# A change to a kernel

A Trainium2 kernel in raw Bass. Each change is traced through the code before it is run; then its result is given, and at the end why.

## The inputs

From the reference program:

~~~python
D_MODEL = 1024
BATCH = 1
SEQ = 256
DEPTH = 2
MEM_LEN = 256
D_FF = 2816
LN_EPS = 1e-5
RMS_EPS = 1e-6
ROPE_THETA = 10000.0
DEEPNORM_ALPHA = (2 * DEPTH) ** 0.25
DEEPNORM_BETA = (8 * DEPTH) ** -0.25
Q_BLOCK = 128
NEG_INF = -1e30
N_BRANCHES = 4
GMLP_CHUNK = 128
GMLP_GROUPS = 4
GMLP_WIDTH = 512
GMLP_GROUP_DIM = GMLP_WIDTH // GMLP_GROUPS
CONV_WIDTH = 512
CONV_K = 3
MLA_HEADS = 8
MLA_Q_RANK = 256
MLA_KV_RANK = 128
MLA_NOPE = 64
MLA_ROPE = 32
MLA_V = 64
NSA_HEADS = 8
NSA_KV_GROUPS = 2
NSA_HPG = NSA_HEADS // NSA_KV_GROUPS
NSA_DIM = 64
NSA_KV_WIDTH = NSA_KV_GROUPS * NSA_DIM
CMP_BLOCK = 32
CMP_STRIDE = 16
SLC_BLOCK = 64
SLC_TOPK = 8
WINDOW = 512
XATTN_HEADS = 4
XATTN_DIM = 128
IN_SPLITS = (GMLP_WIDTH, GMLP_WIDTH,
             CONV_WIDTH, CONV_WIDTH, CONV_WIDTH,
             MLA_Q_RANK, MLA_KV_RANK, MLA_ROPE,
             NSA_HEADS * NSA_DIM) + (NSA_KV_WIDTH,) * 6 + (NSA_HEADS * 3,) + (D_MODEL,) * N_BRANCHES
IN_WIDTH = sum(IN_SPLITS)
def setup_inputs(seed=0):
    out = dict(first_inputs(seed))
    for name, value in second_inputs(seed + 1).items():
        if name != "x":
            out[name + "_2"] = value
    return out
def setup_inputs(seed=0):
    import zlib
    import numpy as np
    out = dict(_drawn_inputs(seed))
    spreads = {}
    factors = {'b_in': 5.232,
     'gmlp_ln_g': 8.0,
     'gmlp_ln_b': 8.0,
     'gmlp_bs': 8.0,
     'mla_qnorm_g': 8.0,
     'mla_kvnorm_g': 8.0,
     'nsa_pe_k': 25.384,
     'nsa_pe_v': 8.0,
     'ple_norm_2': 14.339,
     'gla_gate_bias_2': 3.507,
     'gla_head_norm_2': 3.908,
     'lru_conv_b_2': 3.083,
     'lru_ba_2': 64.0,
     'lru_bx_2': 42.167,
     'hgrn_lb_logits_2': 8.0,
     'hgrn_head_norm_2': 2.842}
    for name, (base, spread) in spreads.items():
        noise = np.random.default_rng([zlib.crc32(name.encode()), seed]).standard_normal(out[name].shape)
        drawn = base * np.exp(spread * noise) if base else spread * noise
        out[name] = __import__('jax').numpy.asarray(drawn.astype(out[name].dtype))
    for name, factor in factors.items():
        out[name] = (out[name] * factor).astype(out[name].dtype)
    return out
~~~

## The kernel

This version passes the check below. Parts that the changes do not touch are left out, as marked.

~~~python
from contextlib import ExitStack
import numpy as np
import concourse.bass as bass
from concourse import mybir
P = 128
F32 = mybir.dt.float32
F32R = mybir.dt.float32r
BF16 = mybir.dt.bfloat16
ACT = mybir.ActivationFunctionType
ALU = mybir.AluOpType
AX = mybir.AxisListType
D = 1024
T = 256
DC = D // P
TT = T // P
FF = 2816
FC = FF // P
DEPTH = 2
ALPHA = float((2 * DEPTH) ** 0.25)
LN_EPS, RMS_EPS = 1e-5, 1e-6
N_CMP, CMP = 15, 16
NEG = -1e30
Z_QL, Z_KVL, Z_V, Z_KC, Z_VC, Z_MISC, Z_KS, Z_KW, Z_VS, Z_VW, Z_Q = 0, 2, 3, 7, 8, 9, 10, 11, 12, 13, 14
Z_CC, Z_CH, Z_CB, Z_U, Z_N = 18, 22, 26, 30, 34
Z_UP, UP_CHUNKS = 21, 14
Z_GATES = 4 * DC
# ... lines 27 to 29 left out
RING = 4
# ... lines 31 to 47 left out
    ffn = 3 * FC
    first = (2 * ffn + Z_N + 3 + Z_GATES + 4 * 4 + DC
             + 4 + 4 + 4 + 4)
# ... lines 51 to 77 left out
def tables():
# ... lines 79 to 117 left out
    after = (p[None] > p[:, None]) * NEG
# ... lines 119 to 122 left out
class Tally:
    def __init__(self):
        self.n, self.it, self.per = {}, None, {}
# ... lines 126 to 128 left out
    def up(self, key, k=1):
        self.n[key] = self.n.get(key, 0) + k
        return self.value(key)
    def enter(self, it, per):
        self.it, self.per, self.start = it, per, dict(self.n)
    def leave(self, trips):
        for key, k in self.per.items():
            grown = self.n.get(key, 0) - self.start.get(key, 0)
            assert grown == k, (key, grown, k)
            self.n[key] = self.start.get(key, 0) + k * trips
        grown = {k for k in self.n if self.n[k] != self.start.get(k, 0)}
        assert grown <= set(self.per), grown - set(self.per)
        self.it, self.per = None, {}
def build_program(nc, stream, small, table, masks, mix_w, mix_b, wcmp, x_in, mem_in, p_in, out):
# ... lines 143 to 146 left out
    with ctx:
        def sb(name, shape, dt=F32):
            return ctx.enter_context(nc.sbuf_tensor(name, shape, dt))
        def sem(name):
            return ctx.enter_context(nc.semaphore(name))
        raw = sb("raw", [P, RAW, 1024])
# ... lines 153 to 160 stand in the diff
        G = sb("G", [P, 2, DC, T])
        BH = sb("BH", [P, DC, T], F32R)
        BL = sb("BL", [P, DC, T], F32R)
# ... lines 164 to 175 left out
        S2 = sb("S2", [P, 512])
        S3 = sb("S3", [P, 512])
        S4 = sb("S4", [P, 512])
        EPS = sb("EPS", [P, 3])
# ... lines 180 to 185 left out
        KC = sb("KC", [P, 2, CMP])
        VCs = sb("VCs", [CMP, P])
        VCB = sb("VCB", [P, 4, P])
# ... lines 189 to 194 stand in the diff
        hi_done, lo_done, block_begun = sem("hi_done"), sem("lo_done"), sem("block_begun")
# ... lines 196 to 201 stand in the diff
        lam_abs, gate_abs, gate_ln, cum_ready, cum_exp, k_decayed = (sem("lam_abs"), sem("gate_abs"), sem("gate_ln"),
                                                                     sem("cum_ready"), sem("cum_exp"), sem("k_decayed"))
        lconv_done, lconv_hi, lconv_split = sem("lconv_done"), sem("lconv_hi"), sem("lconv_split")
        lru_arg, lru_a, lru_var, lru_sqrt = sem("lru_arg"), sem("lru_a"), sem("lru_var"), sem("lru_sqrt")
        gelu_arg, gelu_tanh, tanh_done = sem("gelu_arg"), sem("gelu_tanh"), sem("tanh_done")
        f_bounded, f_logged, states_done = sem("f_bounded"), sem("f_logged"), sem("states_done")
        o_squared, o_rstd = sem("o_squared"), sem("o_rstd")
        outs_scaled, outs_hi, outs_split = sem("outs_scaled"), sem("outs_hi"), sem("outs_split")
        act_step, dve_step = sem("act_step"), sem("dve_step")
        dve_act, dve_pe, act_dve, act_pe = sem("dve_act"), sem("dve_pe"), sem("act_dve"), sem("act_pe")
        scores_ready, pt_ready, o_ready, o_taken, y_ready = (sem("scores_ready"), sem("pt_ready"), sem("o_ready"),
                                                             sem("o_taken"), sem("y_ready"))
        out_stored, pool_const = sem("out_stored"), sem("pool_const")
        aside_ready, aside_taken = sem("aside_ready"), [sem(f"aside_taken{i}") for i in range(4)]
        lat_sq, lat_rstd, lat_scaled, lat_hi, lat_split = (sem("lat_sq"), sem("lat_rstd"), sem("lat_scaled"), sem("lat_hi"),
                                                           sem("lat_split"))
# ... lines 218 to 223 left out
        def col(name, i=0, k=1):
            a = cols[name][0]
            return SM[:, a + i:a + i + k]
# ... lines 227 to 229 left out
        ONES, IDF = tab("ones"), tab("ident")
# ... lines 231 to 238 left out
        HH, HL = BH, BL
        EB = M
        HID = W8
# ... lines 242 to 247 left out
        def nsa_unit(u):
# ... lines 249 to 251 left out
            return dict(q=Z[s, Z_Q + c, :], k=Z[s, k, :], v=lambda kt: VSW[:, 2 * br + kt, s], row=64 * g, width=64, c=c,
                        first=False, last=u % 4 == 3, opens=u % 4 == 0, gate=3 * (4 * g + c) + 1 + br, scale=0.125, full=False)
# ... lines 254 to 259 left out
        def _(sp):
# ... lines 261 to 277 left out
        def _(pool):
# ... lines 279 to 295 left out
        def _(pe):
            t = Tally()
            t.n.update(block=0, chunk=0)
            def claim():
                m = t.n["chunk"]
                t.up("chunk")
                b = m % RING
                if m >= RING:
                    pe.wait_ge(bank_taken[b], t.value(("round", b)))
                t.up(("round", b))
                return R[:, b, :]
# ... lines 307 to 310 left out
            def three(o, w, hi, lo, start, stop, begins=False, end=None):
                i = pe.matmul(o, wh[w], hi, start=start, stop=False, skip_group_check=True)
                if begins:
                    i.then_inc(block_begun, 1)
                pe.matmul(o, wh[w], lo, start=False, stop=False, skip_group_check=True)
# ... lines 316 to 322 stand in the diff
                    for k in range(k_tiles):
# ... lines 324 to 332 stand in the diff
                    outs.append(claim())
                for k in range(DC):
# ... lines 335 to 347 stand in the diff
                o = [claim(), claim()]
                for b in range(tiles // per):
                    s = weights()
                    for kk in range(per):
                        k = b * per + kk
                        for tt in range(TT):
# ... lines 354 to 361 left out
                            if last:
                                i.then_inc(chunk_ready, 1)
                    if between is not None:
                        between(b)
            def from_dve(k=1):
                pe.wait_ge(dve_pe, t.up(dve_pe, k))
            def from_act(k=1):
                pe.wait_ge(act_pe, t.up(act_pe, k))
            def taken(m):
                pe.wait_ge(bank_taken[m % RING], m // RING + 1)
            def split_ready(k):
# ... lines 373 to 381 left out
            def need(s, k=1):
                pe.wait_ge(s, t.up(s, k))
# ... lines 384 to 395 stand in the diff
                    for c in range(DC):
# ... lines 397 to 403 stand in the diff
                        up_pair()
                        down(j)
                    t.leave((FC - 2) // 4)
# ... lines 407 to 409 left out
            def stats(n, wait):
                o = claim()
                for c in range(n[0]):
                    wait(c)
                    i = pe.matmul(o[:, 0:T], ONES, n[1](c), start=c == 0, stop=c == n[0] - 1, skip_group_check=True)
                i.then_inc(chunk_ready, 1)
            def norm(n, src, mean, wait=None, centring=None, scaling=None):
                if mean:
                    stats((n, src), wait)
                if centring is not None:
                    centring()
                stats((n, lambda c: W8[:, c, :]), lambda c: from_act())
                if scaling is not None:
                    scaling()
            def scores(u, a):
                S = Y[:, u % 2, :]
                if a["full"]:
                    for tt in range(TT):
                        i = pe.matmul(S[:, tt * T:tt * T + T], a["q"][:, tt * P:tt * P + P], a["k"], start=True, stop=True,
                                      skip_group_check=True)
# ... lines 430 to 444 left out
            def values(u, a):
# ... lines 446 to 455 left out
                lo = 0 if a["full"] else P
# ... lines 457 to 699 left out
            def hgrn():
# ... lines 701 to 714 left out
                def outer(j):
                    copied_of("hgrn", f"kt{j}")
                    kv = [spare(f"kv{j}a"), spare(f"kv{j}b")]
                    for m in range(2):
                        for h in range(2):
                            for r in range(2):
                                a, w, k = slice(64 * r, 64 * r + 64), (2 * m + h) * P, (2 * m + h) * P
                                v = (2 * j + h) * P
                                i = pe.matmul(kv[r][:, w:w + P], KT[a, j, k:k + P], V[a, m, v:v + P], start=True, stop=True,
                                              skip_group_check=True)
                                if m == 1 and h == 1:
                                    i.then_inc(aside_ready, 1)
                def read(j):
# ... lines 728 to 730 left out
                    for h in range(2):
                        for n in range(4):
                            a, w = (2 * n + h) * P, h * T + n * 64
                            i = pe.matmul(o[:, w:w + 64], S[:, a:a + P], Z[:, 2 * j + h, n * 64:n * 64 + 64], start=True, stop=True,
                                          skip_group_check=True)
# ... lines 736 to 781 left out
                first = t.n["chunk"]
                together(3, BH, BL, piece_ready)
                for _ in range(DC - 3):
                    dense(BH, BL)
# ... lines 786 to 792 stand in the diff
                norm(DC, xs, True, lambda c: from_dve())
                first = mixer(l)
                from_dve()
                dense(BH, BL)
                def mem_keys():
                    dense(BH, BL)
                    dense(BH, BL)
                def mem_values():
                    dense(BH, BL)
# ... lines 802 to 819 stand in the diff
                        dense(BH[:, 2:4, :], BL[:, 2:4, :], k_tiles=2)
                norm(DC, None, False, scaling=project)
                together(2, XH, XL, split_ready)
# ... lines 823 to 827 left out
        def _(act):
            t = Tally()
            t.n.update(hi=0, chunk=0, begun=1)
            def split_next():
                n = t.n["hi"]
                if t.it is None and n >= NB:
                    return
                act.wait_ge(raw_landed[n % RAW], t.up(("raw", n % RAW), 16))
                if n >= SPLIT:
                    act.wait_ge(block_begun, t.up("begun"))
                t.up("hi")
                act.activation(wh[:, n % SPLIT, :], raw[:, n % RAW, :], ACT.Copy).then_inc(hi_done, 1)
            def step(i):
                i.then_inc(act_step, 1)
                act.wait_ge(act_step, t.up(act_step))
            def give_dve(i):
                i.then_inc(act_dve, 1)
                act.wait_ge(act_dve, t.up(act_dve))
            def give_pe(i):
                i.then_inc(act_pe, 1)
                act.wait_ge(act_pe, t.up(act_pe))
            def from_dve(k=1):
                act.wait_ge(dve_act, t.up(dve_act, k))
            def chunk():
                m = t.n["chunk"]
                act.wait_ge(chunk_ready, t.up("chunk"))
                t.up(("round", m % RING))
                return m, R[:, m % RING, :]
            def skip(k):
                for _ in range(k):
                    m = t.n["chunk"]
                    t.up("chunk")
                    t.up(("round", m % RING))
            def take(i, m, wait=True):
                i.then_inc(bank_taken[m % RING], 1)
                if wait:
                    act.wait_ge(bank_taken[m % RING], t.value(("round", m % RING)))
# ... lines 865 to 870 left out
            def need(s, k=1):
                act.wait_ge(s, t.up(s, k))
            def roots(stage, j, buffers):
                o = ready_of(stage, f"ss{j}")
# ... lines 875 to 885 stand in the diff
                    split_next()
# ... lines 887 to 892 stand in the diff
                        pair(j + 1)
                        split_next()
                    t.leave((FC - 2) // 4)
# ... lines 896 to 904 left out
            def norm(n, src, mean, scale, eps, bias, hi, keep=False, squared=None, made=None):
                act.preload_act_table_set("natural_log_exp_and_others")
                if mean:
                    skip(1)
                for c in range(n):
                    from_dve()
                    give_pe(act.activation(W8[:, c, :], src(c), ACT.Square))
                    if squared is not None:
                        squared(c)
                rstd(n, scale, eps)
                if not keep:
                    act.preload_act_table_set("exp_and_others")
                if hi is not None:
                    for c in range(n):
                        from_dve()
                        b = 0.0 if bias is None else bias(c)
                        give_dve(act.activation(hi[:, c, :], W8[:, c, :], ACT.Identity, bias=b))
                        if made is not None:
                            made(c)
            def softmax(u, a):
# ... lines 925 to 927 left out
                for tt in range(TT):
                    i = act.activation(PR[:, b, cuts[tt]:cuts[tt + 1]], S[:, cuts[tt]:cuts[tt + 1]], ACT.Exp, scale=a["scale"],
                                       bias=nm[:, b, tt:tt + 1], accum_out=ls[:, b, tt:tt + 1])
# ... lines 931 to 960 left out
                def up():
                    for _ in range(3):
                        split_next()
                    skip(8)
                    for j in range(4):
                        m, o = chunk()
                        act.activation(KM[0:64, 2 * j, :], o[0:64, 0:T], ACT.Copy)
                        take(act.activation(KM[64:128, 2 * j + 1, :], o[64:128, 0:T], ACT.Copy), m, wait=False)
                    for tt in range(TT):
                        m, o = chunk()
                        take(act.activation(VM[:, tt, :], o, ACT.Copy), m, wait=False)
                    o = ready("place")
                    act.activation(KM[64:128, 0:8:2, :], o[64:128, 0:T].unsqueeze(1).to_broadcast([64, 4, T]),
                                   ACT.Copy).then_inc(kv_up, 1)
                    took(act.activation(KM[0:64, 1:8:2, :], o[0:64, 0:T].unsqueeze(1).to_broadcast([64, 4, T]), ACT.Copy), "place")
# ... lines 976 to 1057 left out
            def cross():
                for tt in range(TT):
                    m, o = chunk()
                    take(act.activation(Z[:, 8 + 2 * tt:10 + 2 * tt, :].rearrange("p a t -> p (a t)"), o, ACT.Copy), m, wait=False)
# ... lines 1062 to 1069 left out
                for _ in range(4):
                    split_next()
                skip(DC)
# ... lines 1073 to 1079 stand in the diff
                    split_next()
                    plain(Z[:, z, :], scale)
                for j in range(4):
# ... lines 1083 to 1086 left out
                act.activation(BH[:, 0:4, :], Z[:, 22:26, :], ACT.Copy).then_inc(lconv_hi, 1)
# ... lines 1088 to 1091 left out
                act.activation(LC[:, 3, :], LC[:, 3, :], ACT.Ln, bias=EPS[:, 2:3]).then_inc(gate_ln, 1)
# ... lines 1093 to 1110 left out
                for j in range(8):
                    m, o = chunk()
                    take(act.activation(W8[:, j, :], o[:, 0:T], ACT.Tanh, scale=0.5, bias=LC[:, 1 + j // 4, j % 4:j % 4 + 1]), m,
                         wait=False)
# ... lines 1115 to 1135 left out
                def gate(j):
                    split_next()
                    m, o = chunk()
                    act.activation(M[:, 4 + j, :], o[:, 0:T], ACT.Tanh, scale=0.5).then_inc(tanh_done, 1)
# ... lines 1140 to 1142 left out
                act.activation(g, g, ACT.Tanh, scale=0.7978845608028654).then_inc(gelu_tanh, 1)
                for j in range(1, 4):
                    gate(j)
                piece_hi(0, flat(O[:, 0:2, :]))
                split_next()
# ... lines 1148 to 1157 stand in the diff
                def silu_part(c):
                    split_next()
                    m, o = chunk()
                    if c >= 8:
                        evicted(12 + c - 8)
                    act.activation(W8[:, c % 8, :], o[:, 0:T], ACT.Tanh, scale=0.5).then_inc(tanh_done, 1)
                def logs(b):
                    need(f_bounded)
                    v = W8[:, 4 * b:4 * b + 4, :]
                    act.activation(v, v, ACT.Ln).then_inc(f_logged, 1)
# ... lines 1168 to 1233 left out
                for c in range(16):
                    silu_part(c)
                    aside(c)
# ... lines 1237 to 1245 stand in the diff
                act.activation(IDB[:, :], IDF, ACT.Copy)
                give_pe(act.activation(CMSK[:, :, :].rearrange("p a b -> p (a b)"), Z[:, 1, P:T], ACT.Copy))
            split_next()
            for c in range(DC):
                act.wait_ge(x_landed[c // 4], 16)
                give_dve(act.activation(XH[:, c, :], X[:, c, :], ACT.Copy))
                if c == 3:
                    split_next()
# ... lines 1254 to 1263 stand in the diff
                act.dma_start(BSR, mix_b[l]).then_inc(mix_landed, 16)
                mixer(l)
# ... lines 1266 to 1290 stand in the diff
                def projected(c):
# ... lines 1292 to 1298 stand in the diff
                act.wait_ge(bank_taken[m % RING], t.value(("round", m % RING)))
                for c in range(DC):
                    split_next()
                    m, o = chunk()
# ... lines 1303 to 1308 stand in the diff
                act.dma_start(out[:, 2 * q:2 * q + 2, :], X[:, 2 * q:2 * q + 2, :]).then_inc(out_stored, 16)
            act.wait_ge(out_stored, 64)
        @block.vector
        def _(dve):
            t = Tally()
            t.n.update(chunk=0)
            def step(i):
                i.then_inc(dve_step, 1)
                dve.wait_ge(dve_step, t.up(dve_step))
            def give_act(i):
                i.then_inc(dve_act, 1)
                dve.wait_ge(dve_act, t.up(dve_act))
            def give_pe(i):
                i.then_inc(dve_pe, 1)
                dve.wait_ge(dve_pe, t.up(dve_pe))
            def from_act(k=1):
                dve.wait_ge(act_dve, t.up(act_dve, k))
            def chunk():
                m = t.n["chunk"]
                dve.wait_ge(chunk_ready, t.up("chunk"))
                t.up(("round", m % RING))
                return m, R[:, m % RING, :]
            def skip(k):
                for _ in range(k):
                    m = t.n["chunk"]
                    t.up("chunk")
                    t.up(("round", m % RING))
            def take(i, m):
                i.then_inc(bank_taken[m % RING], 1)
                dve.wait_ge(bank_taken[m % RING], t.value(("round", m % RING)))
            def taken():
# ... lines 1340 to 1365 stand in the diff
                return Y[:, n % 4, :]
            def took_of(i, stage, name):
# ... lines 1368 to 1370 left out
            def need(s, k=1):
                dve.wait_ge(s, t.up(s, k))
# ... lines 1373 to 1390 left out
                return Y[:, c // 2, (c % 2) * T:(c % 2) * T + T]
            def add_y(alpha, give):
                for c in range(DC):
# ... lines 1394 to 1406 stand in the diff
                y, v, w = S3[:, 0:width], S2[:, 0:width], S4[:, 0:width] if width > T else S4[:, T:T + width]
                take(ts_(v, o[:, 0:width], scale, eps, ALU.mult, ALU.add), m)
                step(tt_(w, y, y, ALU.mult))
                step(stt(w, w, -0.5, v, ALU.mult, ALU.mult))
                step(stt(y, w, 1.5, y, ALU.add, ALU.mult))
            def norm(n, src, mean, scale, eps, gain, bias, hi, lo, between=0, behind=0):
                if mean:
                    m, o = chunk()
                    for c in range(n):
# ... lines 1416 to 1418 left out
                        else:
                            take(i, m)
                            dve.sem_inc(dve_act, 1)
# ... lines 1422 to 1480 left out
            def mixer(l):
# ... lines 1482 to 1633 left out
                dve.sem_inc(dve_pe, 1)
# ... lines 1635 to 1642 left out
                for h in range(2):
                    v = slice(4 * h, 4 * h + 4)
                    from_act()
                    i = tt_(BL[:, v, :], G[:, 0, v, :], BH[:, v, :].bitcast(F32), ALU.subtract)
                give_pe(i)
            def cross():
# ... lines 1649 to 1655 stand in the diff
                    dve.wait_ge(bank_taken[(base + m) % RING], (base + m) // RING + 1)
                ready = lambda name: ready_of("gla", name)
                took = lambda i, name: took_of(i, "gla", name)
                lam, half_a, half_x, lam_e, gain = (LC[:, r, :] for r in range(5))
# ... lines 1660 to 1746 left out
                heads(1)
                piece_low(0, flat(O[:, 0:2, :]))
# ... lines 1749 to 1756 stand in the diff
                gain, total = LC[:, 4, 1:2], c8[:, 0:4, :].rearrange("p a b -> p (a b)")
                ts_(gain, col("hg_hn"), 0.25, None, ALU.mult)
                l0, l1 = col("lb0", 0, DC), col("lb1", 0, DC)
# ... lines 1760 to 1841 left out
                product(2)
                roots("hgrn", 3, ROOTS_H, o2(3), gain)
# ... lines 1844 to 1861 stand in the diff
                skip(1)
                norm(DC, xs, True, 1.0 / D, LN_EPS, lambda c: col(f"ln2_g{l}", c), lambda c: col(f"ln2_b{l}", c), XH, XL,
# ... lines 1864 to 1878 stand in the diff
                def embed():
                    from_act()
# ... lines 1881 to 1893 stand in the diff
                    skip(1)
# ... lines 1895 to 1900 stand in the diff
    u, v, cb, cc, ch, ql, kvl, kr, q, kc, vc, ks, vs, kw, vw, gt, ga = at[:17]
    run = lambda a, n: list(range(a, a + n))
# ... lines 1903 to 2033 left out
~~~

## The check

Each version is built for the chip and then run in the instruction-level simulator with its race detector on. The run must end, and the outputs must be finite and agree with the reference within bounds. A version can fail by a data race, a semaphore race, a deadlock, NaN or inf, wrong values, a read of memory that it has not written, or a refusal by the build. The simulator fills memory that was never written with NaN and refuses most reads of bytes that still belong to an earlier tile. The race detector takes semaphore waits and drains, with what follows from them, as order. Queue order serves between TensorE's matmuls and transposes, except in the row-tile case below; on another engine it does not order a compute instruction's write after an earlier compute instruction's read, whatever the distance. It also counts as data races, when nothing orders them, two engines on one PSUM bank and 32-partition quadrant, reads included; two matmuls from different row tiles of one tiling mode into one bank and quadrant; and two Pool instructions in which different Q7 cores both read or both write the same 16 partitions, the cores being counted from each operand's start partition. A wait on an engine's compute instruction covers its earlier compute instructions. Most reads of SBUF or PSUM bytes last written under another tensor's name are refused, padding included.

## Change 1, to the kernel above

~~~diff
--- before.py
+++ after.py
@@ -153,8 +153,9 @@
         wh = sb("wh", [P, SPLIT, 1024], F32R)
         wl = sb("wl", [P, SPLIT, 1024], F32R)
         X = sb("X", [P, DC, T])
-        XH = sb("XH", [P, DC, T], F32R)
-        XL = sb("XL", [P, DC, T], F32R)
+        XHB = sb("XHB", [P, DC, T + 2], F32R)
+        XLB = sb("XLB", [P, DC, T + 2], F32R)
+        XH, XL = XHB[:, :, 0:T], XLB[:, :, 0:T]
         W8 = sb("W8", [P, DC, T])
         M = sb("M", [P, DC, T])
         Z = sb("Z", [P, Z_N, T])
@@ -189,6 +190,7 @@
         c8 = sb("c8", [P, 6, 8])
         LB = sb("LB", [P, 3, DC])
         LC = sb("LC", [P, 5, 4])
+        BB = sb("BB", [P, 2, 2])
         Y = ctx.enter_context(nc.psum_tensor("Y", [P, 4, 512], F32))
         R = ctx.enter_context(nc.psum_tensor("R", [P, RING, 512], F32))
         raw_landed = [sem(f"raw_landed{i}") for i in range(RAW)]
@@ -196,6 +198,7 @@
         chunk_ready = sem("chunk_ready")
         bank_taken = [sem(f"bank_taken{i}") for i in range(RING)]
         small_landed, x_landed, wcmp_landed = sem("small_landed"), [sem("x_landed0"), sem("x_landed1")], sem("wcmp_landed")
+        mean_ready = sem("mean_ready")
         lb_shifted, lb_exp, stored_ready = sem("lb_shifted"), sem("lb_exp"), sem("stored_ready")
         mix_landed, in_landed = sem("mix_landed"), sem("in_landed")
         p_split = sem("p_split")
@@ -316,7 +319,7 @@
                 i = pe.matmul(o, wl[w], hi, start=False, stop=stop, skip_group_check=True)
                 if end is not None:
                     i.then_inc(end, 1)
-            def dense(hi, lo, k_tiles=DC, ready=None):
+            def dense(hi, lo, k_tiles=DC, ready=None, width=T):
                 s = weights()
                 for j in range(8 // k_tiles):
                     o = claim()
@@ -324,9 +327,9 @@
                         if ready is not None and j == 0:
                             ready(k)
                         a = (j * k_tiles + k) * P
-                        three(o[:, 0:T], (slice(None), s, slice(a, a + P)), hi[:, k, :], lo[:, k, :], k == 0,
+                        three(o[:, 0:width], (slice(None), s, slice(a, a + P)), hi[:, k, :], lo[:, k, :], k == 0,
                               k == k_tiles - 1, begins=j == 0 and k == 0, end=chunk_ready if k == k_tiles - 1 else None)
-            def together(n, hi, lo, ready):
+            def together(n, hi, lo, ready, width=T):
                 slots, outs = [], []
                 for _ in range(n):
                     slots.append(weights())
@@ -335,13 +338,13 @@
                     ready(k)
                     for j, (s, o) in enumerate(zip(slots, outs)):
                         w = (slice(None), s, slice(k * P, k * P + P))
-                        i = pe.matmul(o[:, 0:T], wh[w], hi[:, k, :], start=k == 0, stop=False, skip_group_check=True)
+                        i = pe.matmul(o[:, 0:width], wh[w], hi[:, k, :], start=k == 0, stop=False, skip_group_check=True)
                         if k == 0 and j == 0:
                             i.then_inc(block_begun, 1)
-                        i = pe.matmul(o[:, 0:T], wh[w], lo[:, k, :], start=False, stop=False, skip_group_check=True)
+                        i = pe.matmul(o[:, 0:width], wh[w], lo[:, k, :], start=False, stop=False, skip_group_check=True)
                         if k == DC - 1 and j > 0:
                             i.then_inc(block_begun, 1)
-                        i = pe.matmul(o[:, 0:T], wl[w], hi[:, k, :], start=False, stop=k == DC - 1, skip_group_check=True)
+                        i = pe.matmul(o[:, 0:width], wl[w], hi[:, k, :], start=False, stop=k == DC - 1, skip_group_check=True)
                         if k == DC - 1:
                             i.then_inc(chunk_ready, 1)
             def tokens_major(hi, lo, per=2, tiles=DC, between=None):
@@ -384,12 +387,20 @@
             def piece_ready(k):
                 if k % 2 == 0:
                     need(outs_split)
-            def ffn(ready):
+            def means(wait):
+                o = claim()
+                for c in range(DC):
+                    wait(c)
+                    i = pe.matmul(o[:, 0:T], ONES, X[:, c, :], start=c == 0, stop=c == DC - 1, skip_group_check=True)
+                i.then_inc(mean_ready, 1)
+                return o
+            def ffn(kind, sums=None):
+                hi, lo, width = (XHB, XLB, T + 2) if kind == "ln" else (XH, XL, T)
                 for b in range(4):
                     pe.matmul(Y[:, b, :], ZB[:, 0:P], ZB[:, :], start=True, stop=False, skip_group_check=True)
                 def up_pair():
-                    dense(XH, XL)
-                    dense(XH, XL)
+                    dense(hi, lo, width=width)
+                    dense(hi, lo, width=width)
                 def down(f, end=None):
                     from_dve()
                     s = weights()
@@ -397,7 +408,14 @@
                         three(Y[:, c // 2, (c % 2) * T:(c % 2) * T + T], (slice(None), s, slice(c * P, c * P + P)),
                               HH[:, f % 2, :], HL[:, f % 2, :], False, False, begins=c == 0,
                               end=end if c % 2 == 1 else None)
-                together(2, XH, XL, ready)
+                if kind == "rms":
+                    sums = claim()
+                together(2, hi, lo, split_ready, width)
+                if kind != "first":
+                    for c in range(DC):
+                        from_act()
+                        i = pe.matmul(sums[:, T:2 * T], ONES, W8[:, c, :], start=c == 0, stop=c == DC - 1, skip_group_check=True)
+                    i.then_inc(chunk_ready, 1)
                 with pe.Fori(0, (FC - 2) // 4) as it:
                     t.enter(it, {"block": BODY, "chunk": 8, dve_pe: 4, **{("round", b): 2 for b in range(RING)}})
                     for j in range(4):
@@ -786,7 +804,7 @@
                 return first
             pe.wait_ge(pool_const, 4)
             xs = lambda c: X[:, c, :]
-            ffn(split_ready)
+            ffn("first")
             pe.wait_ge(small_landed, 48)
             from_act()
             for l in range(DEPTH):
@@ -802,18 +820,16 @@
                     tokens_major(BH, BL)
                 norm(DC, xs, True, lambda c, f=first: taken(f + c), centring=mem_keys, scaling=mem_values)
                 first = cross()
-                norm(DC, xs, True, lambda c, f=first: taken(f + c))
-                ffn(split_ready)
-                norm(DC, xs, True, lambda c: from_dve())
+                ffn("ln", means(lambda c, f=first: taken(f + c)))
                 if l + 1 < DEPTH:
-                    ffn(split_ready)
+                    ffn("ln", means(lambda c: from_dve()))
+                else:
+                    norm(DC, xs, True, lambda c: from_dve())
             for l in range(DEPTH):
-                norm(DC, None, False)
-                ffn(split_ready)
+                ffn("rms")
                 norm(DC, None, False)
                 gla() if l == 0 else hgrn()
-                norm(DC, None, False)
-                ffn(split_ready)
+                ffn("rms")
                 def project():
                     pe.wait_ge(p_split, l + 1)
                     for _ in range(2):
@@ -875,11 +891,41 @@
                 v, y = buffers[j % 2]
                 step(act.activation(v[:, 0:512], o, ACT.Ln, scale=1.0 / 128 if stage == "gla" else 1.0 / 512, bias=EPS[:, 1:2]))
                 act.activation(y[:, 0:512], v[:, 0:512], ACT.Exp, scale=-0.5).then_inc(o_rstd, 1)
-            def ffn(late=None):
+            def piece(c, gain):
+                from_dve()
+                give_dve(act.activation(XH[:, c, :], X[:, c, :], ACT.Identity, scale=gain(c)))
+                give_pe(act.activation(W8[:, c, :], X[:, c, :], ACT.Square))
+            def pieces(gain, bias=None):
+                act.preload_act_table_set("natural_log_exp_and_others")
+                if bias is not None:
+                    give_dve(act.activation(XHB[:, :, T:T + 2], bias.unsqueeze(2).to_broadcast([P, DC, 2]), ACT.Copy))
+                for c in range(DC):
+                    piece(c, gain)
+            def last_splits(gain):
+                for c in range(DC - 1):
+                    split_next()
+                    if c == 0:
+                        act.preload_act_table_set("natural_log_exp_and_others")
+                    for p in {1: (0,), 2: (1, 2), 3: (3,), 4: (4,), 5: (5,), 6: (6, 7)}.get(c, ()):
+                        piece(p, gain)
+                skip(DC)
+            def late_root(eps):
+                m = t.n["chunk"]
+                act.wait_ge(chunk_ready, m + 3)
+                skip(1)
+                step(act.activation(S2[:, 0:T], R[:, m % RING, T:2 * T], ACT.Ln, scale=1.0 / D, bias=EPS[:, eps:eps + 1]))
+                give_dve(act.activation(S3[:, 0:T], S2[:, 0:T], ACT.Exp, scale=-0.5))
+                act.preload_act_table_set("exp_and_others")
+            def ffn(kind, late=None):
                 def hidden(j):
-                    m, o = chunk()
-                    give_dve(act.activation(EB[:, j % 2, :], o[:, 0:T], ACT.Tanh, scale=0.5))
-                    skip(1)
+                    if kind == "first":
+                        m, o = chunk()
+                        give_dve(act.activation(EB[:, j % 2, :], o[:, 0:T], ACT.Tanh, scale=0.5))
+                        skip(1)
+                    else:
+                        from_dve()
+                        give_dve(act.activation(EB[:, j % 2, :], M[:, 2 + j % 2, :], ACT.Tanh, scale=0.5))
+                        skip(2)
                 def pair(j):
                     split_next()
                     hidden(j)
@@ -887,6 +933,8 @@
                 pair(0)
                 per = {"hi": BODY, "chunk": 8, "begun": BODY, act_dve: 4, **{("round", b): 2 for b in range(RING)},
                        **{("raw", r): 32 for r in range(RAW)}}
+                if kind != "first":
+                    per[dve_act] = 4
                 with act.Fori(0, (FC - 2) // 4) as it:
                     t.enter(it, per)
                     for j in range(4):
@@ -1073,7 +1121,7 @@
             def piece_hi(j, src):
                 need(outs_scaled)
                 act.activation(flat(BH[:, 2 * j:2 * j + 2, :]), src, ACT.Copy).then_inc(outs_hi, 1)
-            def gla():
+            def gla(after):
                 c = mixer0_chunks()
                 base = t.n["chunk"]
                 def column(z, scale=1.0):
@@ -1148,10 +1196,8 @@
                 piece_hi(1, flat(Z[:, 18:20, :]))
                 piece_hi(2, flat(Z[:, 20:22, :]))
                 piece_hi(3, flat(O[:, 2:4, :]))
-                for _ in range(DC - 1):
-                    split_next()
-                skip(DC)
-            def hgrn():
+                last_splits(after)
+            def hgrn(after):
                 base = t.n["chunk"]
                 def evicted(m):
                     act.wait_ge(bank_taken[(base + m) % RING], (base + m) // RING + 1)
@@ -1237,9 +1283,7 @@
                 split_next()
                 piece_hi(2, flat(Z[:, 28:30, :]))
                 piece_hi(3, flat(Z[:, 30:32, :]))
-                for _ in range(DC - 1):
-                    split_next()
-                skip(DC)
+                last_splits(after)
             def constants():
                 act.wait_ge(small_landed, 48)
                 act.activation(CAUS[:, :], flat(Z[:, 0:2, :])[:, 0:3 * P], ACT.Copy)
@@ -1254,10 +1298,9 @@
             split_next()
             act.wait_ge(pool_const, 4)
             xs = lambda c: X[:, c, :]
-            ffn(constants)
+            ffn("first", constants)
             t.up(y_ready, 4)
             for l in range(DEPTH):
-                ln = lambda i: norm(DC, xs, True, 1.0 / D, 0, lambda c: col(f"ln{i}_b{l}", c), XH)
                 norm(DC, xs, True, 1.0 / D, 0, lambda c: col(f"ln1_b{l}", c), XH, keep=True)
                 act.dma_start(WC[:, :, :], wcmp[l]).then_inc(wcmp_landed, 16)
                 act.dma_start(WS[:, :, :], mix_w[l]).then_inc(mix_landed, 16)
@@ -1266,25 +1309,28 @@
                 mem_key(0)
                 norm(DC, xs, True, 1.0 / D, 0, lambda c: col(f"ln2_b{l}", c), XH, squared=mem_squared, made=mem_made)
                 cross()
-                ln(3)
-                ffn()
+                pieces(lambda c: col(f"ln3_g{l}", c), col(f"ln3_b{l}", 0, DC))
+                late_root(0)
+                ffn("ln")
                 t.up(y_ready, 4)
                 if l + 1 < DEPTH:
-                    ln(4)
+                    pieces(lambda c: col(f"ln4_g{l}", c), col(f"ln4_b{l}", 0, DC))
+                    late_root(0)
+                    ffn("ln")
+                    t.up(y_ready, 4)
                 else:
                     norm(DC, xs, True, 1.0 / D, 0, None, None)
-                if l + 1 < DEPTH:
-                    ffn()
-                    t.up(y_ready, 4)
             for l in range(DEPTH):
                 rms = lambda: norm(DC, xs, False, 1.0 / D, 1, None, XH)
-                rms()
-                ffn()
+                if l == 0:
+                    pieces(lambda c: col("ffn_g0_0", c))
+                late_root(1)
+                ffn("rms")
                 t.up(y_ready, 4)
                 rms()
-                gla() if l == 0 else hgrn()
-                rms()
+                (gla if l == 0 else hgrn)(lambda c: col(f"ffn_g{l}_1", c))
                 act.dma_start(G[:, 0, 0:2, :], p_in[l]).then_inc(in_landed, 16)
+                late_root(1)
                 def embed():
                     act.wait_ge(in_landed, t.up(in_landed, 16))
                     give_dve(act.activation(BH[:, 2:4, :], G[:, 0, 0:2, :], ACT.Copy))
@@ -1292,7 +1338,7 @@
                     if c % 4 == 0:
                         split_next()
                     plain(M[:, c, :])
-                ffn(embed)
+                ffn("rms", embed)
                 t.up(y_ready, 4)
                 norm(DC, xs, False, 1.0 / D, 1, None, XH, made=projected)
                 m = t.n["chunk"] - 1
@@ -1303,6 +1349,11 @@
                     take(act.activation(W8[:, c, :], o[:, 0:T], ACT.Tanh, scale=0.5), m)
                     act.sem_inc(act_dve, 1)
                     t.up(act_dve)
+                    if l + 1 < DEPTH and c > 0:
+                        piece(c - 1, lambda c: col(f"ffn_g{l + 1}_0", c))
+                if l + 1 < DEPTH:
+                    piece(DC - 1, lambda c: col(f"ffn_g{l + 1}_0", c))
+                    act.preload_act_table_set("natural_log_exp_and_others")
             norm(DC, xs, False, 1.0 / D, 1, None, None)
             for q in range(4):
                 act.wait_ge(stored_ready, 2 * q + 2)
@@ -1340,26 +1391,93 @@
                 m = t.n["chunk"] - 1
                 dve.wait_ge(bank_taken[m % RING], t.value(("round", m % RING)))
             tt_, ts_, stt = dve.tensor_tensor, dve.tensor_scalar, dve.scalar_tensor_tensor
-            def ffn(scale, late=None):
-                def hidden(j):
-                    b = j % 2
-                    e, h = EB[:, b, :], HID[:, b, :]
-                    from_act()
-                    m, o = chunk()
-                    take(stt(e, e, 1.0, o[:, 0:T], ALU.add, ALU.mult), m)
-                    m, o = chunk()
-                    take(stt(h, e, 0.5 * scale, o[:, 0:T], ALU.mult, ALU.mult), m)
-                    step(dve.tensor_copy(HH[:, b, :], h))
-                    give_pe(tt_(HL[:, b, :], h, HH[:, b, :].bitcast(F32), ALU.subtract))
+            def split_hidden(j):
+                h = HID[:, j % 2, :]
+                step(dve.tensor_copy(HH[:, j % 2, :], h))
+                give_pe(tt_(HL[:, j % 2, :], h, HH[:, j % 2, :].bitcast(F32), ALU.subtract))
+            def hidden_first(j):
+                e, h = EB[:, j % 2, :], HID[:, j % 2, :]
+                from_act()
+                m, o = chunk()
+                take(stt(e, e, 1.0, o[:, 0:T], ALU.add, ALU.mult), m)
+                m, o = chunk()
+                take(stt(h, e, 0.25, o[:, 0:T], ALU.mult, ALU.mult), m)
+                split_hidden(j)
+            def hidden_rms(j):
+                e, h, a, v = EB[:, j % 2, :], HID[:, j % 2, :], M[:, 2 + j % 2, :], HID[:, 2 + j % 2, :]
+                m, o = chunk()
+                give_act(tt_(a, o[:, 0:T], S3[:, 0:T], ALU.mult))
+                from_act()
+                take(stt(e, e, 1.0, o[:, 0:T], ALU.add, ALU.mult), m)
+                m, o = chunk()
+                take(tt_(v, o[:, 0:T], S4[:, 0:T], ALU.mult), m)
+                step(tt_(h, e, v, ALU.mult))
+                split_hidden(j)
+            def hidden_ln(j):
+                e, h, a, v = EB[:, j % 2, :], HID[:, j % 2, :], M[:, 2 + j % 2, :], HID[:, 2 + j % 2, :]
+                b1, b3 = BB[:, j % 2, 0:1], BB[:, j % 2, 1:2]
+                m, o = chunk()
+                tt_(a, o[:, 0:T], S3[:, 0:T], ALU.mult)
+                take(dve.tensor_copy(b1, o[:, T:T + 1]), m)
+                give_act(ts_(a, a, b1, None, ALU.add))
+                from_act()
+                step(stt(e, e, 1.0, a, ALU.add, ALU.mult))
+                m, o = chunk()
+                tt_(v, o[:, 0:T], S4[:, 0:T], ALU.mult)
+                take(ts_(b3, o[:, T:T + 1], 0.25, None, ALU.mult), m)
+                step(stt(h, v, b3, e, ALU.add, ALU.mult))
+                split_hidden(j)
+            def ffn(kind, late=None, gain=None, bias=None):
+                hidden = {"first": hidden_first, "rms": hidden_rms, "ln": hidden_ln}[kind]
+                def scaled(c):
+                    step(stt(X[:, c, :], X[:, c, :], gain(c), S3[:, 0:T], ALU.mult, ALU.mult))
+                    step(ts_(X[:, c, :], X[:, c, :], bias(c), None, ALU.add))
                 hidden(0)
-                with dve.Fori(0, (FC - 2) // 4) as it:
-                    t.enter(it, {"chunk": 8, dve_step: 4, dve_pe: 4, act_dve: 4, **{("round", b): 2 for b in range(RING)}})
-                    for j in range(4):
-                        hidden(j + 1)
-                    t.leave((FC - 2) // 4)
+                if kind == "ln":
+                    for j in range(1, FC - 1):
+                        hidden(j)
+                        if 2 <= j < 2 + DC:
+                            scaled(j - 2)
+                else:
+                    per = {"chunk": 8, dve_step: 4, dve_pe: 4, act_dve: 4, **{("round", b): 2 for b in range(RING)}}
+                    if kind == "rms":
+                        per[dve_act], per[dve_step] = 4, 8
+                    with dve.Fori(0, (FC - 2) // 4) as it:
+                        t.enter(it, per)
+                        for j in range(4):
+                            hidden(j + 1)
+                        t.leave((FC - 2) // 4)
                 if late is not None:
                     late()
                 hidden(FC - 1)
+            def piece_of_x(c, gain):
+                from_act()
+                give_pe(stt(XL[:, c, :], X[:, c, :], gain(c), XH[:, c, :].bitcast(F32), ALU.mult, ALU.subtract))
+            def late_root(eps):
+                from_act()
+                m = t.n["chunk"]
+                skip(1)
+                v, y, w, q = S2[:, 0:T], S3[:, 0:T], S4[:, T:2 * T], S4[:, 0:T]
+                take(ts_(v, R[:, m % RING, T:2 * T], 1.0 / D, eps, ALU.mult, ALU.add), m)
+                step(tt_(w, y, y, ALU.mult))
+                step(stt(w, w, -0.5, v, ALU.mult, ALU.mult))
+                step(stt(y, w, 1.5, y, ALU.add, ALU.mult))
+                if eps == RMS_EPS:
+                    step(stt(q, y, 0.25, y, ALU.mult, ALU.mult))
+                else:
+                    step(ts_(q, y, 0.25, None, ALU.mult))
+            def entry_ln(gain, bias):
+                from_act()
+                step(tt_(XLB[:, :, T:T + 2], bias.unsqueeze(2).to_broadcast([P, DC, 2]), XHB[:, :, T:T + 2].bitcast(F32),
+                         ALU.subtract))
+                m = t.n["chunk"]
+                need(mean_ready)
+                for c in range(DC):
+                    give_act(stt(X[:, c, :], R[:, m % RING, 0:T], -1.0 / D, X[:, c, :], ALU.mult, ALU.add))
+                    if c > 0:
+                        piece_of_x(c - 1, gain)
+                piece_of_x(DC - 1, gain)
+                late_root(LN_EPS)
             def ready_of(stage, name):
                 n = aside_number(stage, name)
                 dve.wait_ge(aside_ready, n + 1)
@@ -1394,13 +1512,17 @@
                     if c % 2 == 0:
                         dve.wait_ge(y_ready, t.up(y_ready))
                     give(stt(X[:, c, :], X[:, c, :], alpha, ybank(c), ALU.mult, ALU.add))
-            def add_chunks(alpha, signal_act=False):
+            def add_chunks(alpha, gain=None):
                 for c in range(DC):
                     m, o = chunk()
                     take(stt(X[:, c, :], X[:, c, :], alpha, o[:, 0:T], ALU.mult, ALU.add), m)
-                    if signal_act:
+                    if gain is not None:
                         dve.sem_inc(dve_act, 1)
                         t.up(dve_act)
+                        if c > 0:
+                            piece_of_x(c - 1, gain)
+                if gain is not None:
+                    piece_of_x(DC - 1, gain)
             def sharpen(scale, eps, width=T):
                 from_act()
                 m, o = chunk()
@@ -1649,7 +1771,7 @@
                 skip(4)
                 attention([cross_unit(h) for h in range(4)], lambda u: None)
                 split(BH[:, 0:4, :], BL[:, 0:4, :], O[:, :, :])
-            def gla():
+            def gla(after):
                 c = mixer0_chunks()
                 base = t.n["chunk"]
                 def evicted(m):
@@ -1749,8 +1871,8 @@
                 piece_low(1, flat(Z[:, 18:20, :]))
                 piece_low(2, flat(Z[:, 20:22, :]))
                 piece_low(3, flat(O[:, 2:4, :]))
-                add_chunks(1.0, signal_act=True)
-            def hgrn():
+                add_chunks(1.0, after)
+            def hgrn(after):
                 base = t.n["chunk"]
                 def evicted(m):
                     dve.wait_ge(bank_taken[(base + m) % RING], (base + m) // RING + 1)
@@ -1844,18 +1966,24 @@
                 product(3)
                 piece_low(2, o2(2))
                 piece_low(3, o2(3))
-                add_chunks(1.0, signal_act=True)
+                add_chunks(1.0, after)
             for c in range(DC):
                 dve.wait_ge(x_landed[c // 4], 16)
                 from_act()
                 give_pe(tt_(XL[:, c, :], X[:, c, :], XH[:, c, :].bitcast(F32), ALU.subtract))
             xs = lambda c: X[:, c, :]
-            ffn(0.5)
+            ffn("first")
             dve.wait_ge(small_landed, 48)
             for l in range(DEPTH):
                 ln = lambda i: norm(DC, xs, True, 1.0 / D, LN_EPS, lambda c: col(f"ln{i}_g{l}", c),
                                     lambda c: col(f"ln{i}_b{l}", c), XH, XL)
-                add_y(ALPHA, give_pe)
+                def late_ln_ffn(i):
+                    gain, bias = lambda c: col(f"ln{i}_g{l}", c), lambda c: col(f"ln{i}_b{l}", c)
+                    entry_ln(gain, col(f"ln{i}_b{l}", 0, DC))
+                    ffn("ln", gain=gain, bias=bias)
+                    add_y(ALPHA, give_pe)
+                if l == 0:
+                    add_y(ALPHA, give_pe)
                 ln(1)
                 mixer(l)
                 add_chunks(ALPHA)
@@ -1864,15 +1992,13 @@
                      between=2, behind=3)
                 cross()
                 add_chunks(ALPHA)
-                ln(3)
-                ffn(0.5)
-                add_y(ALPHA, give_pe)
+                late_ln_ffn(3)
                 if l + 1 < DEPTH:
-                    ln(4)
+                    late_ln_ffn(4)
                 else:
                     norm(DC, xs, True, 1.0 / D, LN_EPS, lambda c: col(f"ln4_g{l}", c), lambda c: col(f"ln4_b{l}", c), None, None)
-                if l + 1 < DEPTH:
-                    ffn(0.5)
+            for c in range(DC):
+                piece_of_x(c, lambda c: col("ffn_g0_0", c))
             for l in range(DEPTH):
                 def rms(gain, behind=0):
                     norm(DC, xs, False, 1.0 / D, RMS_EPS, lambda c: col(gain, c), None, XH, XL, behind=behind)
@@ -1881,13 +2007,13 @@
                     i = tt_(BL[:, 2:4, :], G[:, 0, 0:2, :], BH[:, 2:4, :].bitcast(F32), ALU.subtract)
                     i.then_inc(p_split, 1)
                     dve.wait_ge(p_split, l + 1)
-                rms(f"ffn_g{l}_0")
-                ffn(0.5)
+                late_root(RMS_EPS)
+                ffn("rms")
                 add_y(1.0, give_act)
                 rms(f"mix_g{l}")
-                gla() if l == 0 else hgrn()
-                rms(f"ffn_g{l}_1")
-                ffn(0.5, embed)
+                (gla if l == 0 else hgrn)(lambda c: col(f"ffn_g{l}_1", c))
+                late_root(RMS_EPS)
+                ffn("rms", embed)
                 add_y(1.0, give_act)
                 rms(f"ple_g{l}", behind=8)
                 for c in range(DC):
@@ -1895,6 +2021,10 @@
                     from_act()
                     step(stt(M[:, c, :], W8[:, c, :], 1.0, M[:, c, :], ALU.add, ALU.mult))
                     give_act(stt(X[:, c, :], M[:, c, :], 0.5, X[:, c, :], ALU.mult, ALU.add))
+                    if l + 1 < DEPTH and c > 0:
+                        piece_of_x(c - 1, lambda c: col(f"ffn_g{l + 1}_0", c))
+                if l + 1 < DEPTH:
+                    piece_of_x(DC - 1, lambda c: col(f"ffn_g{l + 1}_0", c))
             norm(DC, xs, False, 1.0 / D, RMS_EPS, lambda c: col("final_g", c), None, None, None)
 def in_columns():
     at = np.cumsum([0, 512, 512, 512, 512, 512, 256, 128, 32, 512] + [128] * 6 + [24] + [D] * 4)
~~~

### Trace

1. Hunks in order.
 - XH and XL become views of XHB/XLB `[P, DC, T + 2]`. BB is added.
 - `mean_ready` is added.
 - `dense` and `together` get a width.
 - PE gets `means`; `ffn(kind, sums)` adds a statistics group into `R[m, T:2T]` after the first pair.
 - The PE main loop drops the norms before most ffns.
 - ACT gets `piece`, `pieces`, `last_splits`, `late_root`; its `hidden` reads `M[:, 2 + j % 2]`.
 - The ACT tails of gla and hgrn call `last_splits`.
 - The ACT main loop calls `pieces`/`late_root`, and the embedding gate loop calls `piece(c - 1, ...)`.
 - DVE gets three `hidden` forms, `piece_of_x`, `late_root`, `entry_ln`; `add_chunks` takes a gain.
 - The DVE main loop calls them, also inside the embedding gate loop.

2. Loop tallies. FC = 22, so a loop covers j = 1..20 in 5 trips of 4. DVE "rms": `split_hidden` steps once and `step(tt_(h, e, v` once, so 8 per trip, as `per[dve_step] = 8`. `give_act` comes once per hidden, 4 per trip, on both sides. The "ln" form is unrolled for `range(1, FC - 1)` = 20, plus 0 and 21. ACT sees the same 22 increments. The counts close.

3. Statistics bank, "rms". PE claims m for `sums`, then m+1 and m+2. The pair adds 2 to `chunk_ready` and the sums add the third. ACT waits `chunk_ready, m + 3`, and DVE then does `from_act()`, `skip(1)` and `take`. `hidden(0)` wants m+2, already met. The next claim of that bank is m+4, which waits for the take. Closed.

4. Statistics bank, "ln". Does the PE write to `R[m, T:2T]` meet DVE's reads of `R[m, 0:T]`? The sums come after `together`, whose `ready(k)` is `split_ready` for k = 0..7. The body of `split_ready` is left out; the first ffn feeds it with `give_pe` of XL from DVE. `piece_of_x(7)` follows the eighth mean read, so every read precedes the sums. `start=True` there clears bits only, and the mean group is finished. Closed on that reading.

5. `hidden_ln`. `tt_(a, ...)` is followed by `take(dve.tensor_copy(b1, ...))`, which waits and covers both. Then `ts_(a, a, b1` reads both. The same holds for v and b3. HID 2 and 3 are W8 rows 2 and 3, which PE has read before `late_root` lets DVE on. `scaled` steps between its two writes of X. Closed.

6. Bias columns. `pieces` writes `XHB[:, :, T:T + 2]` with no `from_dve`. Before ln4 of l = 0, PE may still read those columns in the second dense of j = 21. The ACT ffn tail is left out. The visible splits are 2 + 60, and 2 more if `pair(21)` ends it, against 66 blocks. A balanced stream would need two more splits, whose `block_begun` waits would reach past that dense if SPLIT is 4. SPLIT is also left out. This stays unproved, and no verdict rests on it.

7. `last_splits`. With c = 1 comes piece 0, with c = 2 pieces 1 and 2, up to c = 6 with 6 and 7. DVE's add c precedes its `piece_of_x(c - 1)`. ACT's piece 2 needs add 2, which needs only piece 0. PE's last eight blocks read BH and BL (`together(3, BH, BL, piece_ready)`, `dense(BH, BL)`), not XH. So early writes of XH are harmless here, and no cycle forms.

8. Embedding gate, l = 0. Here the last eight chunks are read by ACT: `m, o = chunk()`, `take(act.activation(W8[:, c, :], o[:, 0:T], ACT.Tanh, scale=0.5), m)`. Their operands are the normalised pieces: ACT `norm(DC, xs, False, 1.0 / D, 1, None, XH, made=projected)`, DVE `rms(f"ple_g{l}", behind=8)` into XH and XL, PE `together(2, XH, XL, split_ready)`. That call yields outputs 0 and 1. Outputs 2..7 come from lines 823 to 827, left out. They are columns of the same projection, so they need the same normalised rows; no copy of XH elsewhere is printed.

9. The new line is `if l + 1 < DEPTH and c > 0: piece(c - 1, ...)`. Call the gate outputs g0..g7.
 - Trip c = 0: ACT waits for g0, takes it, raises act_dve. DVE computes M and `give_act(stt(X[:, 0, :] ...))`.
 - Trip c = 1: ACT waits for g1 and takes it. Then `piece(0)`: `from_dve()` is met by X row 0, and `act.activation(XH[:, 0, :], X[:, 0, :], ACT.Identity, scale=gain(c))` overwrites XH row 0.
 - PE is at g2 by then, which reads all eight rows of XH, row 0 included.

10. Does a wait order those? `from_dve` leads to DVE, which did `skip(1)` and `from_act()` for its gate chunk, so it knows only what ACT knows: g0 and g1. ACT's `chunk()` at c = 1 covers g1 only. `split_next()` waits on `block_begun`, which proves the blocks before the begun one finished. With three splits ahead and four slots, it reaches g1's block. With more slots it reaches less. Nothing waits for g2.

11. Could PE have run through g7 already? RING = 4, so g6 uses g2's bank. `claim` waits `bank_taken[b]`, and ACT takes g2 only in trip c = 2, after `piece(0)` in program order. So g6 cannot start before the take of g2, which follows the overwrite of XH row 0 in program order. g2 to g4 read it unordered. A middle trip, c = 4, writes row 3 while g5 may be running. Trip c = 7 writes row 6 after g7 is ready, which is harmless, and the final `piece(DC - 1)` likewise.

12. The same on DVE: `piece_of_x(c - 1, ...)` writes `XL[:, c - 1, :]` from c = 1 on, with `from_act()` tied to ACT's piece. PE still reads XL rows in g2 onwards. W8 itself is safe: DVE has read W8 row c - 1 before it gives X row c - 1. Engines run unsynchronised without a semaphore, as the Trainium skill's architecture page says.

13. Weighing. The loops, the statistics bank and the tails close. Step 6 is only possible. Step 8 to 12 stands on every schedule: ACT's write of XH row 0 and PE's read in g2 have no order, and g6 and g7 would multiply a row already replaced. Wrong values would follow, but the detector would meet the unordered pair first. The residual doubt is the left-out dense calls. Forecast: a data race on XH and XL in the embedding gate of layer 0.

Verdict before the run: it fails with a data race (chance of passing: 8 in 100).

### Result

The version failed with a data race.

~~~text
RaceCondition: Single-core race (core 0)
WRITE(XHB) without proper synchronization with prior op READ(XHB) which is PE instruction #16503, but this WRITE is only synchronized with PE instructions through #16476.
Prior Instruction I-11483 :  PE Matmult out=[dt.float32@R_set+1536:[[2048, 128], [1, 256]]] in=[dt.float32r@XHB_set:[[2064, 128], [1, 256]], dt.float32r@wl_set+1024:[[4096, 128], [1, 128]]] start_tensor_calc=False stop_tensor_calc=False tile_size=(128, 128) tile_position=(0, 0) 
Current Instruction I-17375 : ACT Activation wait:S[dve_act]>=329 out=[dt.float32r@XHB_set:[[2064, 128], [1, 256]]] in=[dt.float32@X_set:[[2048, 128], [1, 256]], 0, dt.float32@SM_set+474:[[814, 128], [1, 1]], 0] func=ActivationFunctionType.Identity  update:S[act_dve]++1
~~~

## Trying a fix

Steps 8 to 12 found this. The WRITE(XHB) waiting for `dve_act` 329 is `piece(0)` in trip c = 1. PE #16503 reads row 0 for a later gate output, while ACT's order reaches only #16476. Both engines' pieces must follow the last gate chunk.

~~~diff
--- before.py
+++ after.py
@@ -1350,8 +1350,7 @@
                     act.sem_inc(act_dve, 1)
                     t.up(act_dve)
-                    if l + 1 < DEPTH and c > 0:
-                        piece(c - 1, lambda c: col(f"ffn_g{l + 1}_0", c))
                 if l + 1 < DEPTH:
-                    piece(DC - 1, lambda c: col(f"ffn_g{l + 1}_0", c))
+                    for c in range(DC):
+                        piece(c, lambda c: col(f"ffn_g{l + 1}_0", c))
                     act.preload_act_table_set("natural_log_exp_and_others")
             norm(DC, xs, False, 1.0 / D, 1, None, None)
@@ -2022,8 +2021,7 @@
                     step(stt(M[:, c, :], W8[:, c, :], 1.0, M[:, c, :], ALU.add, ALU.mult))
                     give_act(stt(X[:, c, :], M[:, c, :], 0.5, X[:, c, :], ALU.mult, ALU.add))
-                    if l + 1 < DEPTH and c > 0:
-                        piece_of_x(c - 1, lambda c: col(f"ffn_g{l + 1}_0", c))
                 if l + 1 < DEPTH:
-                    piece_of_x(DC - 1, lambda c: col(f"ffn_g{l + 1}_0", c))
+                    for c in range(DC):
+                        piece_of_x(c, lambda c: col(f"ffn_g{l + 1}_0", c))
             norm(DC, xs, False, 1.0 / D, RMS_EPS, lambda c: col("final_g", c), None, None, None)
 def in_columns():
~~~

ACT waits for all eight gate chunks before its first XH write, and DVE's XL writes follow ACT's through `from_act`. Both engines now keep the order of eight gate increments and then eight pieces, so every semaphore total stays as it was. W8 and X rows remain ordered by `from_dve`. The remaining risk is a later fault in layer 1, above all in the hgrn tail; it uses `last_splits` as gla did. Chance of passing: 85 in 100.

The patched version passed the check.

The run confirms that moving both engines' pieces behind the gate loop removes the reported race and that nothing behind it fails the check; the patched version was not run on a chip. The patch cures the fault. It gives up only the overlap of the first seven pieces with the gate loop of layer 0. The XL hunk was not tested alone.

## Why change 1 failed

Between engines the check takes only semaphore waits and drains, with what follows from them, as order, so a write must be ordered by them after every earlier read of the same bytes on another engine. Before the change, the next writes of XH and XL came from the norm that followed the gate loop. By then ACT had waited for all eight gate chunks, and DVE followed ACT.

A chip would be harmed: the seventh output waits for a take that follows the overwrite in ACT's order, so it would multiply replaced data (not run).

The trace in hindsight. Steps 9 to 11 decided it and hold. Step 8 rested on left-out `dense` calls for outputs 2 to 7; the reported PE read of XHB after the synchronised point supports it. Step 4 leaned on the left-out body of `split_ready`. Step 10 left the number of slots open; the partition step of `wl` in the message, 4096, is `SPLIT` times 1024 and gives four. The number of splits ahead stayed an assumption. Step 6's doubt about `XHB[:, :, T:T + 2]` before ln4 concerns lines that the patched version keeps, so the check found no race there; a chip is not thereby shown safe. The XL half in step 12 was never reported by a run.

To carry over. When an operand's refill is moved into a loop that consumes a projection's outputs one by one, check that each refill write is ordered, by a wait or by what follows from one, after the last output's read of the bytes it replaces, since every output reads all its contraction rows.
